# A change to a kernel

A Trainium2 kernel in raw Bass. Each change is traced through the code before it is run; then its result is given, and at the end why.

## The inputs

From the reference program:

~~~python
D_MODEL = 1024
BATCH = 1
SEQ = 512
DEPTH = 2
CHUNK = 64
Q_BLOCK = 128
N_EVEN = (DEPTH + 1) // 2
N_ODD = DEPTH // 2
CONV_WIDTH = D_MODEL // 2
CONV_KERNEL = 31
RWKV_WIDTH = D_MODEL // 2
RWKV_HEAD = 64
RWKV_HEADS = RWKV_WIDTH // RWKV_HEAD
DECAY_LORA = 64
AAA_LORA = 64
GATE_LORA = 160
RWKV_IN = 3 * RWKV_WIDTH + DECAY_LORA + AAA_LORA + GATE_LORA
EVEN_IN = 2 * CONV_WIDTH + RWKV_IN
DIFF_HEADS = 8
DIFF_HEAD_DIM = 64
DIFF_V_DIM = 2 * DIFF_HEAD_DIM
DIFF_WIDTH = DIFF_HEADS * DIFF_V_DIM
ROPE_DIM = DIFF_HEAD_DIM // 4
ROPE_THETA = 500000.0
PEER_HEADS = 8
PEER_KEYS = 128
PEER_EXPERTS = PEER_KEYS * PEER_KEYS
PEER_QDIM = 256
PEER_HALF = PEER_QDIM // 2
PEER_TOPK = 16
PEER_TOKEN_BLOCK = 128
NORM_EPS = 1e-6
LN_EPS = 1e-5
RWKV_GN_EPS = 64e-5
kernel_name = "hybrid_conv_rwkv7_diffattn_peer_trunk"
~~~

The reference program's inputs, by name, type and shape:

~~~text
x: float32 [1, 512, 1024]
c: float32 [1, 1024]
positions: int32 [1, 512]
ada_w: float32 [2, 1024, 6144]
ada_b: float32 [2, 6144]
norm_mix_g: float32 [2, 1024]
norm_ffn_g: float32 [2, 1024]
hyb_w_in: float32 [1, 1024, 2848]
conv_w: float32 [1, 31, 512]
conv_b: float32 [1, 512]
conv_ln_g: float32 [1, 512]
conv_ln_b: float32 [1, 512]
rwkv_mu: float32 [1, 1824]
rwkv_w0: float32 [1, 512]
rwkv_w2: float32 [1, 64, 512]
rwkv_a0: float32 [1, 512]
rwkv_a2: float32 [1, 64, 512]
rwkv_g2: float32 [1, 160, 512]
rwkv_k_k: float32 [1, 512]
rwkv_k_a: float32 [1, 512]
rwkv_r_k: float32 [1, 8, 64]
rwkv_ln_g: float32 [1, 512]
rwkv_ln_b: float32 [1, 512]
hyb_w_out: float32 [1, 1024, 1024]
diff_w_qkv: float32 [1, 1024, 3072]
diff_lq1: float32 [1, 64]
diff_lk1: float32 [1, 64]
diff_lq2: float32 [1, 64]
diff_lk2: float32 [1, 64]
diff_subln_g: float32 [1, 128]
diff_w_out: float32 [1, 1024, 1024]
peer_w_q: float32 [2, 1024, 2048]
peer_subkeys: float32 [2, 2, 128, 128]
peer_u: float32 [2, 16384, 1024]
peer_v: float32 [2, 16384, 1024]
final_g: float32 [1024]
~~~

## The kernel

This version passes the check below. Parts that the changes do not touch are left out, as marked.

~~~python
import math
from contextlib import ExitStack
import numpy as np
import concourse.bass as bass
from concourse import mybir
F32 = mybir.dt.float32
I32 = mybir.dt.int32
U32 = mybir.dt.uint32
ALU = mybir.AluOpType
ACT = mybir.ActivationFunctionType
AX = mybir.AxisListType
P = 128
D = 1024
S = 512
KD = D // P
TB = S // P
COLS = 512
RING = 2
PAGE = 2048
PAGES = 14
TILES = 4
CONV_K = 31
EVEN_IN = 2848
HEAD = 64
CH = 64
NC = S // CH
DIFF_HEADS = 8
HALF_ROPE = 8
ROPE_THETA = 500000.0
KEYS = 128
TOPK = 16
PEER_HEADS = 8
SLOTS = PEER_HEADS * TOPK
EXPERTS = KEYS * KEYS
GROUP = 8
# ... lines 36 to 39 left out
class Core:
    def __init__(self, nc, stack, A):
        self.nc, self.stack, self.A = nc, stack, A
        self.open_sems = []
        self.turns_sp, self.turns_pe, self.turns_act, self.turns_dve, self.turns_pool = (
            stack.enter_context(nc.semaphore("turns_" + n)) for n in ("sp", "pe", "act", "dve", "pool"))
        self.x = self.sb("x_res", [P, TB, D])
        self.h = self.sb("h_tok", [P, TB, D])
        self.hT = self.sb("h_chan", [P, KD, S])
        self.mod = self.sb("mod_rows", [P, 6, D])
        self.gain = self.sb("gain_row", [P, D])
        self.pages = self.sb("pages", [P, PAGES, PAGE])
        self.ident = self.sb("ident", [P, P])
        self.small = self.sb("small", [P, 64])
        self.cond = self.sb("cond", [P, KD, P])
        self.rows = self.sb("c_rows", [P, 1, P])
        self.psum = stack.enter_context(nc.psum_tensor("banks", [P, 8, COLS], F32))
    def sb(self, name, shape, dtype=F32):
        return self.stack.enter_context(self.nc.sbuf_tensor(name, shape, dtype))
    def sem(self, name):
        self.open_sems.append(self.nc.alloc_semaphore(name))
        return self.open_sems[-1]
# ... lines 62 to 64 left out
            def _(pool):
                self.nc.clear_and_free_semaphores(self.open_sems)
        self.open_sems = []
    def page(self, first, count=1):
        return self.pages[:, first:first + count, :].rearrange("p a b -> p (a b)")
# ... lines 70 to 73 left out
def over(ap, shape, axis):
    return ap.unsqueeze(axis).broadcast_to(shape)
def row(vec):
    return vec.unsqueeze(0).broadcast_to([P, vec.shape[0]])
def setup(core, stream):
    nc, A = core.nc, core.A
    c_loaded, ident_steps = core.sem("c_loaded"), core.sem("ident_steps")
    core.x_loaded = core.sem("x_loaded")
    x_loaded = core.x_loaded
    with nc.Block() as block:
        @block.sync
        def _(sp):
            sp.dma_start(core.rows[0:KD, 0, :], A["c"].rearrange("a (k p) -> (a k) p", p=P)).then_inc(c_loaded, 16)
            stream.start(sp)
            sp.dma_start(core.mod[:, :, :].rearrange("p a b -> p (a b)"), row(A["ada_b"][0])).then_inc(x_loaded, 16)
            sp.dma_start(core.x[:, :, :], A["x"][0].rearrange("(b p) d -> p b d", p=P)).then_inc(x_loaded, 16)
            sp.wait_ge(c_loaded, 16)
        @block.gpsimd
        def _(pool):
            pool.memset(core.ident[:, :], 0.0).then_inc(ident_steps, 1)
            pool.wait_ge(ident_steps, 1)
            pool.affine_select(out=core.ident[:, :], in_=core.ident[:, :], compare_op=ALU.not_equal, fill=1.0,
                               base=0, pattern=[[-1, P]], channel_multiplier=1).then_inc(ident_steps, 1)
            pool.wait_ge(ident_steps, 2)
def columns(core, name, cols, rows, blocks):
    nc = core.nc
    loaded, cleared, turned = core.sem(name + "_loaded"), core.sem(name + "_cleared"), core.sem(name + "_turned")
    count = sum(len(b) for b in blocks)
    with nc.Block() as block:
        @block.vector
        def _(dve):
            dve.memset(rows[:, :, :], 0.0).then_inc(cleared, 1)
            dve.wait_ge(turned, len(blocks))
            for b in range(len(blocks)):
                dve.tensor_copy(cols[:, b, :], core.psum[:, b, 0:P])
        @block.sync
        def _(sp):
            sp.wait_ge(cleared, 1)
            for b, parts in enumerate(blocks):
                for first, src in parts:
                    sp.dma_start(rows[first:first + src.shape[0], b, 0:src.shape[1]], src).then_inc(loaded, 16)
        @block.tensor
        def _(pe):
            pe.wait_ge(loaded, 16 * count)
# ... lines 118 to 127 stand in the diff
    def start(self, sp):
        for s in range(RING):
            self.load(sp, s, s, COLS)
def weight_stream(core, stream, product, evacuate, engine="vector", first_wait=None):
    name = stream.name
    chunk_done, half_free = core.sem(name + "_chunk_done"), core.sem(name + "_half_free")
    reader_turns = core.turns_dve if engine == "vector" else core.turns_act
    n_cols = stream.w.shape[2]
    pairs = n_cols // COLS // RING
    rest = [(c, min(COLS, n_cols - c * COLS)) for c in range(pairs * RING, (n_cols + COLS - 1) // COLS)]
    with core.nc.Block() as block:
        @block.sync
        def _(sp):
            def load(c, s, width):
                sp.wait_ge(chunk_done, c + 1)
                sp.sem_inc(core.turns_sp, 1)
                stream.load(sp, c, s, width)
            if pairs > 1:
                with sp.Fori(1, pairs) as i:
                    for s in range(RING):
                        load(i * RING + s, s, COLS)
            for c, width in rest:
                load(c, c % RING, width)
        @block.tensor
        def _(pe):
            pe.sem_inc(chunk_done, RING)
            def multiply(c, i, s, width):
                pe.wait_ge(stream.loaded[s], (i + 1) * 16)
                pe.wait_ge(half_free, c + 1)
                product(pe, s, width).then_inc(chunk_done, 1)
# ... lines 158 to 162 left out
        def reader(e):
            e.sem_inc(half_free, RING)
            if first_wait is not None:
                e.wait_ge(first_wait[0], first_wait[1])
            def read(c, s, width):
                e.wait_ge(chunk_done, c + RING + 1)
# ... lines 169 to 189 left out
def channel_products(core, rhs):
# ... lines 191 to 206 left out
def first_adaln(core, stream):
    silu_done, turned = core.sem("c_silu_done"), core.sem("c_turned")
    column = core.small[:, 0:KD]
    with core.nc.Block() as block:
        @block.tensor
        def _(pe):
            pe.transpose(core.psum[:, 0, 0:KD], core.rows[0:KD, 0, :], core.ident[0:KD, 0:KD]).then_inc(turned, 1)
        @block.scalar
        def _(act):
            act.wait_ge(turned, 1)
            act.activation(column, core.psum[:, 0, 0:KD], ACT.Silu).then_inc(silu_done, 1)
        @block.vector
        def _(dve):
            dve.wait_ge(silu_done, 1)
            dve.tensor_copy(core.cond[:, :, :], over(column, [P, KD, P], 2))
    mod = core.mod[:, :, :].rearrange("p a b -> p (a b)")
    def evacuate(dve, c, s, width):
        cols = bass.ds(c * COLS, COLS)
        dve.tensor_tensor(mod[:, cols], core.psum[:, TB * s, :], mod[:, cols], ALU.add)
    weight_stream(core, stream, adaln_products(core, stream), evacuate, first_wait=(core.x_loaded, 32))
def norm(core, name, g, shift=None, scale=None, stream=None, late=None):
    nc = core.nc
    g_loaded, squares, var_ready, root, block_done, turned, late_done = (
        core.sem(f"{name}_{n}") for n in
# ... lines 231 to 234 left out
    with nc.Block() as block:
        @block.sync
        def _(sp):
            sp.dma_start(core.gain[:, :], row(g)).then_inc(g_loaded, 16)
            if late is not None:
                sp.dma_start(late[0], late[1]).then_inc(late_done, 16)
            if stream is not None:
                stream.start(sp)
            if late is not None:
                sp.wait_ge(late_done, 16)
# ... lines 245 to 285 left out
        def _(pe):
            for k in range(KD):
                for b in range(TB):
                    last = pe.transpose(core.psum[:, k, b * P:(b + 1) * P], core.h[:, b, k * P:(k + 1) * P],
                                        core.ident[:, :])
                last.then_inc(turned, 1)
        @block.vector
        def _(dve):
            for k in range(0, KD, 2):
                dve.wait_ge(turned, k + 1)
                dve.tensor_copy(core.hT[:, k, :], core.psum[:, k, :])
        @block.scalar
        def _(act):
            for k in range(1, KD, 2):
                act.wait_ge(turned, k + 1)
                act.copy(core.hT[:, k, :], core.psum[:, k, :])
def residual(core, stream, gate):
    tmp = core.page(4).rearrange("p (a b) -> p a b", a=TB)
    def evacuate(dve, c, s, width):
        cols = bass.ds(c * COLS, COLS)
        for b in range(TB):
            dve.tensor_tensor(tmp[:, b, :], core.psum[:, TB * s + b, :], gate[:, cols], ALU.mult)
        dve.drain()
        for b in range(TB):
            dve.tensor_tensor(core.x[:, b, cols], core.x[:, b, cols], tmp[:, b, :], ALU.add)
    weight_stream(core, stream, token_products(core, core.hT), evacuate)
Z_VALUE, Z_GATE, Z_R, Z_K, Z_V, Z_LOW = range(4, 10)
MU_ROWS = 15
VECTORS = ["rwkv_w0", "rwkv_a0", "rwkv_k_k", "rwkv_k_a", "rwkv_r_k", "rwkv_ln_g", "rwkv_ln_b",
           "conv_b", "conv_ln_g", "conv_ln_b"]
def even_in(core, stream):
    z = core.page(4, 6).rearrange("p (a b) -> p a b", b=S)
    def evacuate(act, c, s, width):
        for j in range((width + P - 1) // P):
            m = min(P, width - j * P)
            act.copy(z[0:m, bass.ds(c * TILES + j, 1), :].squeeze(1), core.psum[0:m, TB * s + j, :])
    weight_stream(core, stream, channel_products(core, core.hT), evacuate, engine="scalar")
def even_parameters(core, own):
    nc, A = core.nc, core.A
    cols = own.enter_context(nc.sbuf_tensor("even_cols", [P, 2, P], F32))
    rows = core.page(0).rearrange("p (a b) -> p a b", b=P)[:, 0:2, :]
    mu = A["rwkv_mu"][0]
    full = (MU_ROWS - 1) * P
    parts = [(0, mu[0:full].rearrange("(a b) -> a b", b=P)), (MU_ROWS - 1, mu[full:].unsqueeze(0))]
# ... lines 330 to 335 left out
    def par(name, tile):
        at = tile if name == "mu" else MU_ROWS + VECTORS.index(name) * TILES + tile
# ... lines 338 to 341 left out
def conv_module(core, par, tap, later):
# ... lines 343 to 353 left out
    ring = core.page(10, 4).rearrange("p (s k n) -> p s k n", s=RING, k=KD)
# ... lines 355 to 361 left out
    chunk_done, row_ready = core.sem("later_chunk_done"), core.sem("later_row_ready")
    with nc.Block() as block, ExitStack() as rows:
# ... lines 364 to 366 left out
        def _(sp):
            def load(c, s):
                cols = bass.ds(c * COLS, COLS)
                sp.dma_start(ring[:, s, :, :], ada_w[:, :, cols]).then_inc(w_loaded[s], 16)
                sp.dma_start(bias[0:1, s, :], ada_b[:, cols]).then_inc(b_loaded[s], 16)
# ... lines 372 to 390 left out
        def _(pool):
            pool.memset(one_row, 1.0)
            pool.memset(ones, 1.0 / COLS)
            pool.memset(u[:, :, 0:PAD], 0.0)
            pool.drain().then_inc(ones_set, 1)
        @block.scalar
        def _(act):
# ... lines 398 to 411 left out
            for t in range(TILES):
                act.wait_ge(normed, t + 1)
                act.activation(core.hT[:, t, :], acc[:, t, :], ACT.Silu, bias=par("conv_ln_b", t),
                               scale=par("conv_ln_g", t))
# ... lines 416 to 471 left out
    nc, A = core.nc, core.A
# ... lines 473 to 483 left out
    loaded, ones_set, mixed, low_act, w_sum, a_sum, g_sum, w_read, a_read = (
        core.sem("f_" + n) for n in
        ("loaded", "ones_set", "mixed", "low_act", "w_sum", "a_sum", "g_sum", "w_read", "a_read"))
    kk_sq, ss_sum, ss_read, root, cum_done, exps, rk_ready, rk_sum, kk_done, exp_read = (
        core.sem("f_" + n) for n in
        ("kk_sq", "ss_sum", "ss_read", "root", "cum_done", "exps", "rk_ready", "rk_sum", "kk_done", "exp_read"))
# ... lines 490 to 493 left out
        def _(sp):
            for dst, src in ((w2, A["rwkv_w2"][0]), (a2, A["rwkv_a2"][0]), (g2, A["rwkv_g2"][0][0:P, :]),
                             (g2b, A["rwkv_g2"][0][P:, :])):
                sp.dma_start(dst, src).then_inc(loaded, 16)
# ... lines 498 to 647 left out
        def _(pool):
            for n in range(2):
                half = slice(n * CH, (n + 1) * CH)
                pool.iota(bits[half, 0, :], [[0, CH]], base=0, channel_multiplier=1)
                pool.iota(bits[half, 1, :], [[1, CH]], base=0, channel_multiplier=0)
                pool.drain()
            pool.drain().then_inc(iotas, 1)
# ... lines 655 to 705 left out
def rwkv_inverse(core, level):
# ... lines 707 to 711 left out
    PER_BANK = COLS // CH
    GROUPS = TILES
    x_copied, masked, z_done, z_read, x_done, x_read = (
        core.sem("inv_" + n) for n in ("x_copied", "masked", "z_done", "z_read", "x_done", "x_read"))
    wide = "p (n t) -> p n t"
# ... lines 717 to 719 left out
        return dve.tensor_tensor(group(mT, g).rearrange(wide, t=CH), group(mabT, g).rearrange(wide, t=CH),
                                 at_level.broadcast_to([P, PER_BANK, CH]), ALU.mult)
# ... lines 722 to 802 left out
    state_ready, rhs_done, rhs_read, u_done, u_read, s_done, y_done, y_read = (
        core.sem("s_" + n) for n in
        ("state_ready", "rhs_done", "rhs_read", "u_done", "u_read", "s_done", "y_done", "y_read"))
# ... lines 806 to 849 left out
        def _(act):
            for c in range(NC):
                act.wait_ge(y_done, c + 1)
                act.copy(y[:, c, :, :], ps(4 + c % 2)).then_inc(y_read, 1)
# ... lines 854 to 892 left out
        def _(act):
            act.wait_ge(var_ready, 1)
            act.activation(stat[:, 1, :], stat[:, 1, :], ACT.Sqrt).then_inc(root, 1)
# ... lines 896 to 909 left out
        par, tap = even_parameters(core, own)
# ... lines 911 to 927 left out
    def evacuate(act, c, s, width):
        for b in range(TB):
            act.copy(qkv[:, b, bass.ds(c * COLS, COLS)], core.psum[:, TB * s + b, :])
    weight_stream(core, stream, token_products(core, core.hT), evacuate, engine="scalar")
def rotary(core):
    nc, A = core.nc, core.A
# ... lines 934 to 941 left out
    heads = qkv_view(core)[:, :, 0:2 * D].rearrange("p b (m f) -> p b m f", f=HEAD)
    part = [core.page(1)[:, k * maps * HALF_ROPE:(k + 1) * maps * HALF_ROPE]
            .rearrange("p (m f) -> p m f", f=HALF_ROPE) for k in range(4)]
    loaded, angles, sines = core.sem("rope_loaded"), core.sem("rope_angles"), core.sem("rope_sines")
    steps = np.arange(0, 2 * HALF_ROPE, 2, dtype=np.float32) / np.float32(2 * HALF_ROPE)
    freqs = np.float32(1.0) / np.power(np.float32(ROPE_THETA), steps)
    with nc.Block() as block:
        @block.sync
        def _(sp):
            with nc.allow_non_contiguous_dma("one position for each partition"):
                sp.dma_start(pos_i, A["positions"][0].rearrange("(b p) -> p b", p=P)).then_inc(loaded, 16)
        @block.vector
        def _(dve):
# ... lines 955 to 980 left out
            for b in range(TB):
                first, second = heads[:, b, :, 0:HALF_ROPE], heads[:, b, :, HALF_ROPE:2 * HALF_ROPE]
# ... lines 983 to 991 left out
        def _(act):
            act.wait_ge(angles, 1)
            act.activation(sin, sin, ACT.Sin)
            act.activation(cos, cos, ACT.Sin)
            act.drain().then_inc(sines, 1)
def turn_qk(core):
# ... lines 998 to 1000 left out
    turned, even_read, odd_read = core.sem("qk_turned"), core.sem("qk_even_read"), core.sem("qk_odd_read")
# ... lines 1002 to 1013 left out
        def _(dve):
            for t in range(0, tiles, 2):
                dve.wait_ge(turned, t + 1)
                dve.tensor_copy(qk[:, t, :], core.psum[:, t % 8, :]).then_inc(even_read, 1)
        @block.scalar
        def _(act):
            for t in range(1, tiles, 2):
                act.wait_ge(turned, t + 1)
                act.copy(qk[:, t, :], core.psum[:, t % 8, :]).then_inc(odd_read, 1)
def differential(core, lambda_init):
    nc, A = core.nc, core.A
# ... lines 1025 to 1041 left out
    scale = HEAD ** -0.5
    with nc.Block() as block:
        @block.sync
        def _(sp):
            for n, name in enumerate(("diff_lq1", "diff_lk1", "diff_lq2", "diff_lk2")):
                sp.dma_start(lam_rows[:, n, :], row(A[name][0])).then_inc(lam_loaded, 16)
# ... lines 1048 to 1062 left out
        def _(pe):
            def scores(head, i):
                n, j, keys = head * TB + i, i % 2, (i + 1) * P
# ... lines 1066 to 1110 left out
        def _(act):
            act.wait_ge(dots, 1)
            act.activation(dot, dot, ACT.Exp).then_inc(lam_exps, 1)
            act.sem_inc(scores_free, 2)
            act.sem_inc(turned_read, 2)
            def exps(head, i):
                n, j, keys = head * TB + i, i % 2, (i + 1) * P
                act.wait_ge(max_ready, n + 1)
                act.sem_inc(core.turns_act, 1)
# ... lines 1120 to 1123 left out
                act.sem_inc(scores_free, 1)
            def copy_turned(head, i):
                n, j = head * TB + i, i % 2
                act.wait_ge(turned, n + 3)
                act.sem_inc(core.turns_act, 1)
                act.wait_ge(out_done, n + 1)
                act.sem_inc(core.turns_act, 1)
# ... lines 1131 to 1142 left out
        def _(dve):
# ... lines 1144 to 1149 left out
            dve.drain().then_inc(dots, 1)
# ... lines 1151 to 1158 left out
            def maxima(head, i):
                n, j, keys = head * TB + i, i % 2, (i + 1) * P
# ... lines 1161 to 1166 left out
            def combine(head, i):
                n, j, keys = head * TB + i, i % 2, (i + 1) * P
# ... lines 1169 to 1180 left out
            def take_out(head, i):
# ... lines 1182 to 1184 left out
                dve.tensor_copy(core.h[:, i, bass.ds(head * P, P)], core.psum[:, 6 + j, 0:P]).then_inc(out_free, 1)
# ... lines 1186 to 1198 left out
def sub_norm(core, lambda_init, stream):
    nc, A = core.nc, core.A
# ... lines 1201 to 1205 left out
    g_loaded, var_ready, root = core.sem("sub_g_loaded"), core.sem("sub_var_ready"), core.sem("sub_root")
    with nc.Block() as block:
        @block.sync
        def _(sp):
            sp.dma_start(g, row(A["diff_subln_g"][0])).then_inc(g_loaded, 16)
            stream.start(sp)
        @block.vector
        def _(dve):
# ... lines 1214 to 1222 left out
            dve.tensor_scalar(g, g, 1.0 - lambda_init, None, ALU.mult)
            dve.drain()
            dve.tensor_tensor(o, o, over(stat, [P, groups, P], 2), ALU.mult)
            dve.drain()
            dve.tensor_tensor(o, o, over(g, [P, groups, P], 1), ALU.mult)
        @block.scalar
        def _(act):
            act.wait_ge(var_ready, 1)
            act.activation(stat, stat, ACT.Sqrt).then_inc(root, 1)
def odd_mixer(core, l, w_qkv):
    lambda_init = 0.8 - 0.6 * math.exp(-0.3 * l)
    w_out = Stream(core, "w_out1", core.A["diff_w_out"][0])
    qkv_products(core, w_qkv)
    rotary(core)
    turn_qk(core)
    differential(core, lambda_init)
    sub_norm(core, lambda_init, w_out)
    turn(core, "attention_out")
    residual(core, w_out, core.mod[:, 2, :])
# ... lines 1242 to 1285 stand in the diff
    dve.drain()
    for r in range(len(rows)):
        dve.max_index(index[r][:, 0:8], best[r][:, 0:8], rows[r])
        dve.match_replace(work[r], best[r][:, 0:8], rows[r], LEAST)
    dve.drain()
    for r in range(len(rows)):
        dve.max(best[r][:, 8:16], work[r])
    dve.drain()
# ... lines 1294 to 1332 stand in the diff
            else:
                dve.tensor_scalar(digit, top_at, TOPK - 1, None, ALU.bitwise_and)
# ... lines 1335 to 1488 stand in the diff
                bank = 2 * (b % 2)
                if b >= 2:
                    pe.wait_ge(y_read, b - 1)
# ... lines 1492 to 1502 stand in the diff
                        last.then_inc(v_used, 1)
                for half in range(2):
                    last = pe.matmul(core.psum[:, bank + half, :], zeros, core.h[:, 0, half * COLS:(half + 1) * COLS],
# ... lines 1506 to 1515 stand in the diff
        core.later = nc.dram_tensor("adaln_row1", (1, 6 * D), F32, kind="Internal").ap()
        ada0 = Stream(core, "ada0", A["ada_w"][0])
        setup(core, ada0)
        first_adaln(core, ada0)
        w_in = Stream(core, "w_in", A["hyb_w_in"][0])
        norm(core, "norm_mix0", A["norm_mix_g"][0], core.mod[:, 0, :], core.mod[:, 1, :], w_in)
        even_mixer(core, w_in)
        core.retire()
        mod = core.mod[:, :, :].rearrange("p a b -> p (a b)")
        later = core.later.broadcast_to([P, 6 * D])
        peer(core, 0, (mod[:, 0:5 * D], later[:, 0:5 * D]))
        core.retire()
        w_qkv = Stream(core, "qkv", A["diff_w_qkv"][0])
        norm(core, "norm_mix1", A["norm_mix_g"][1], core.mod[:, 0, :], core.mod[:, 1, :], w_qkv,
             late=(mod[:, 5 * D:], later[:, 5 * D:]))
        odd_mixer(core, 1, w_qkv)
        core.retire()
        peer(core, 1)
        core.retire()
        norm(core, "final", A["final_g"])
        stored = core.sem("stored")
        with nc.Block() as block:
            @block.sync
            def _(sp):
                sp.dma_start(out[0].rearrange("(b p) d -> p b d", p=P), core.h[:, :, :]).then_inc(stored, 16)
                sp.wait_ge(stored, 16)
# ... lines 1542 to 1546 left out
def kernel(**inputs):
# ... lines 1548 to 1550 left out
    arrays, A = {}, {}
    for name in _INS:
        a = np.ascontiguousarray(inputs[name])
        arrays[f"in_{name}"] = a
        A[name] = nc.dram_tensor(f"in_{name}", a.shape, mybir.dt.from_np(a.dtype), kind="ExternalInput").ap()
# ... lines 1556 to 1559 left out
~~~

## The check

Each version is built for the chip and then run in the instruction-level simulator with its race detector on. The run must end, and the outputs must be finite and agree with the reference within bounds. A version can fail by a data race, a semaphore race, a deadlock, NaN or inf, wrong values, a read of memory that it has not written, or a refusal by the build. The simulator fills memory that was never written with NaN and refuses most reads of bytes that still belong to an earlier tile.

## Change 1, to the kernel above

~~~diff
--- before.py
+++ after.py
@@ -118,10 +118,10 @@
             for b in range(len(blocks)):
                 pe.transpose(core.psum[:, b, 0:P], rows[:, b, :], core.ident[:, :]).then_inc(turned, 1)
 class Stream:
-    def __init__(self, core, name, w):
+    def __init__(self, core, name, w, first_page=0):
         self.core, self.name = core, name
         self.w = w.rearrange("(k p) n -> p k n", p=P)
-        self.ring = core.page(0, 4).rearrange("p (s k n) -> p s k n", s=RING, k=KD)
+        self.ring = core.page(first_page, 4).rearrange("p (s k n) -> p s k n", s=RING, k=KD)
         self.loaded = [core.sem(f"{name}_w_loaded{s}") for s in range(RING)]
     def load(self, sp, c, s, width):
         sp.dma_start(self.ring[:, s, :, 0:width], self.w[:, :, bass.ds(c * COLS, width)]).then_inc(self.loaded[s], 16)
@@ -1242,44 +1242,18 @@
 SIDES = 2 * PEER_HEADS
 LEAST = -3.0e38
 QUARTERS = 4
+QUARTER_SIDES = SIDES // QUARTERS
+QUARTER_SLOTS = SLOTS // QUARTERS
+QUARTER_GROUPS = QUARTER_SLOTS // GROUP
+LAG = 2
 def peer_views(core):
-    sel = core.page(12)[:, 0:2 * TB * SLOTS].rearrange("p (a b s) -> p a b s", a=2, b=TB)
-    return sel[:, 0, :, :].bitcast(U32), sel[:, 1, :, :]
-def peer_scores(core, l, stream):
-    nc, A = core.nc, core.A
-    name = f"peer{l}"
-    qT = core.page(4, 4).rearrange("p (a t) -> p a t", t=S)
-    def evacuate(act, c, s, width):
-        for j in range(TILES):
-            act.copy(qT[:, bass.ds(c * TILES + j, 1), :].squeeze(1), core.psum[:, TB * s + j, :])
-    weight_stream(core, stream, channel_products(core, core.hT), evacuate, engine="scalar")
-    keysT = core.page(1)[:, 0:2 * KEYS].rearrange("p (a b) -> p a b", a=2)
-    rows = core.page(0)[:, 0:2 * KEYS].rearrange("p (a b) -> p a b", a=2)
-    columns(core, name + "_keys", keysT, rows, [[(0, A["peer_subkeys"][l][side])] for side in range(2)])
-    scores = core.page(8, 4).rearrange("p (b n k) -> p b n k", b=TB, n=SIDES)
-    done, even_read, odd_read = (core.sem(f"{name}_{n}") for n in ("scored", "even_read", "odd_read"))
-    with nc.Block() as block:
-        @block.tensor
-        def _(pe):
-            for n in range(SIDES):
-                if n >= 8:
-                    pe.wait_ge((even_read, odd_read)[n % 2], (n - 8) // 2 + 1)
-                for b in range(TB):
-                    last = pe.matmul(core.psum[:, n % 8, b * P:(b + 1) * P], qT[:, n, b * P:(b + 1) * P],
-                                     keysT[:, n % 2, :], start=True, stop=True)
-                last.then_inc(done, 1)
-        @block.vector
-        def _(dve):
-            for n in range(0, SIDES, 2):
-                dve.wait_ge(done, n + 1)
-                dve.tensor_copy(scores[:, :, n, :], core.psum[:, n % 8, :].rearrange("p (b k) -> p b k", b=TB))\
-                   .then_inc(even_read, 1)
-        @block.scalar
-        def _(act):
-            for n in range(1, SIDES, 2):
-                act.wait_ge(done, n + 1)
-                act.copy(scores[:, :, n, :], core.psum[:, n % 8, :].rearrange("p (b k) -> p b k", b=TB))\
-                   .then_inc(odd_read, 1)
+    sel = core.page(12)[:, 0:2 * TB * SLOTS].rearrange("p (a n) -> p a n", a=2)
+    return sel[:, 0, :].bitcast(U32), sel[:, 1, :]
+def peer_keys(core, l):
+    keysT = core.page(13)[:, PAGE - 2 * KEYS:].rearrange("p (a b) -> p a b", a=2)
+    rows = core.page(13)[:, 0:2 * KEYS].rearrange("p (a b) -> p a b", a=2)
+    columns(core, f"peer{l}_keys", keysT, rows, [[(0, core.A["peer_subkeys"][l][side])] for side in range(2)])
+    return keysT
 def top16(dve, rows, work, best, index):
     for r in range(len(rows)):
         dve.max(best[r][:, 0:8], rows[r])
@@ -1294,39 +1268,37 @@
     for r in range(len(rows)):
         dve.max_index(index[r][:, 8:16], best[r][:, 8:16], work[r])
     dve.drain()
-def selection(core, l, dve, ready, exps):
+def selection(core, l, dve, selected):
     scores = core.page(8, 4).rearrange("p (b n k) -> p b (n k)", b=TB, n=SIDES)
     experts, gates = peer_views(core)
-    wide = core.hT[:, :, :].rearrange("p a b -> p (a b)")
-    cand, work = wide[:, 0:PAGE], wide[:, PAGE:2 * PAGE]
+    rows, heads, slots = QUARTER_SIDES, QUARTER_SIDES // 2, QUARTER_SLOTS
+    small = core.page(13)[:, 0:COLS]
+    cand, work = core.page(13)[:, COLS:2 * COLS], core.page(13)[:, 2 * COLS:3 * COLS]
     hot = work.rearrange("p (s i) -> p s i", i=TOPK)
-    parts = [core.page(13)[:, n * 256:(n + 1) * 256] for n in range(8)]
-    best, where = parts[0], parts[1].bitcast(U32)
-    wheref = parts[2]
-    top, top_at = parts[3][:, 0:SLOTS], parts[3][:, SLOTS:].bitcast(U32)
-    digit, digitf = parts[4][:, 0:SLOTS].bitcast(U32), parts[4][:, SLOTS:]
-    chosen = [parts[5][:, 0:SLOTS], parts[5][:, SLOTS:]]
-    iota16 = parts[6][:, 0:TOPK]
-    total = parts[7][:, 0:PEER_HEADS]
-    def rows_of(page, count):
-        return [page.rearrange("p (r k) -> p r k", r=count)[:, r, :] for r in range(count)]
+    best, where, wheref = small[:, 0:64], small[:, 64:128].bitcast(U32), small[:, 128:192]
+    top, top_at = small[:, 192:224], small[:, 224:256].bitcast(U32)
+    digit, digitf = small[:, 256:288].bitcast(U32), small[:, 288:320]
+    chosen = [small[:, 320:352], small[:, 352:384]]
+    iota16, total = small[:, 384:400], small[:, 400:400 + heads]
+    def rows_of(ap, count):
+        return [ap.rearrange("p (r k) -> p r k", r=count)[:, r, :] for r in range(count)]
     def by_head(ap):
-        return ap.rearrange("p (h s) -> p h s", h=PEER_HEADS)
-    def best_keys(b):
-        top16(dve, rows_of(scores[:, b, :], SIDES), rows_of(work, SIDES), rows_of(best, SIDES), rows_of(where, SIDES))
-        sides = best.rearrange("p (h m i) -> p h m i", h=PEER_HEADS, m=2)
-        dve.tensor_tensor(cand.rearrange("p (h i j) -> p h i j", h=PEER_HEADS, i=TOPK),
-                          over(sides[:, :, 0, :], [P, PEER_HEADS, TOPK, TOPK], 3),
-                          over(sides[:, :, 1, :], [P, PEER_HEADS, TOPK, TOPK], 2), ALU.add)
+        return ap.rearrange("p (h s) -> p h s", h=heads)
+    def choose(k):
+        b, quarter = k // QUARTERS, k % QUARTERS
+        own = slice(k * slots, (k + 1) * slots)
+        scored = scores[:, b, quarter * COLS:(quarter + 1) * COLS]
+        top16(dve, rows_of(scored, rows), rows_of(work, rows), rows_of(best, rows), rows_of(where, rows))
+        sides = best.rearrange("p (h m i) -> p h m i", h=heads, m=2)
+        dve.tensor_tensor(cand.rearrange("p (h i j) -> p h i j", h=heads, i=TOPK),
+                          over(sides[:, :, 0, :], [P, heads, TOPK, TOPK], 3),
+                          over(sides[:, :, 1, :], [P, heads, TOPK, TOPK], 2), ALU.add)
         dve.tensor_copy(wheref, where)
         dve.drain()
-    def best_pairs(b):
-        top16(dve, rows_of(cand, PEER_HEADS), rows_of(work, PEER_HEADS), rows_of(top, PEER_HEADS),
-              rows_of(top_at, PEER_HEADS))
-        dve.tensor_tensor(by_head(gates[:, b, :]), by_head(top),
-                          by_head(top)[:, :, 0:1].broadcast_to([P, PEER_HEADS, TOPK]), ALU.subtract)
-    def expert_numbers(b):
-        keys = wheref.rearrange("p (h m i) -> p h m i", h=PEER_HEADS, m=2)
+        top16(dve, rows_of(cand, heads), rows_of(work, heads), rows_of(top, heads), rows_of(top_at, heads))
+        dve.tensor_tensor(by_head(gates[:, own]), by_head(top),
+                          by_head(top)[:, :, 0:1].broadcast_to([P, heads, TOPK]), ALU.subtract)
+        keys = wheref.rearrange("p (h m i) -> p h m i", h=heads, m=2)
         for m in range(2):
             if m == 0:
                 dve.tensor_scalar(digit, top_at, 4, None, ALU.logical_shift_right)
@@ -1335,154 +1307,204 @@
             dve.drain()
             dve.tensor_copy(digitf, digit)
             dve.drain()
-            dve.tensor_tensor(hot, over(digitf, [P, SLOTS, TOPK], 2), over(iota16, [P, SLOTS, TOPK], 1),
+            dve.tensor_tensor(hot, over(digitf, [P, slots, TOPK], 2), over(iota16, [P, slots, TOPK], 1),
                               ALU.is_equal)
             dve.drain()
-            hot4 = hot.rearrange("p (h s) i -> p h s i", h=PEER_HEADS)
-            dve.tensor_tensor(hot4, hot4, over(keys[:, :, m, :], [P, PEER_HEADS, TOPK, TOPK], 2), ALU.mult)
+            hot4 = hot.rearrange("p (h s) i -> p h s i", h=heads)
+            dve.tensor_tensor(hot4, hot4, over(keys[:, :, m, :], [P, heads, TOPK, TOPK], 2), ALU.mult)
             dve.drain()
             dve.tensor_reduce(chosen[m], hot, AX.X, ALU.add)
             dve.drain()
         dve.scalar_tensor_tensor(chosen[0], chosen[0], float(KEYS), chosen[1], ALU.mult, ALU.add)
         dve.drain()
-        dve.tensor_scalar(experts[:, b, :], chosen[0], float(l * EXPERTS), None, ALU.add)
-        dve.drain().then_inc(ready, 1)
-    def normalise(b):
-        dve.wait_ge(exps, b + 1)
-        dve.tensor_reduce(total, by_head(gates[:, b, :]), AX.X, ALU.add)
+        dve.tensor_scalar(experts[:, own], chosen[0], float(l * EXPERTS), None, ALU.add)
+        dve.drain().then_inc(selected, QUARTER_GROUPS)
+    def normalise(k):
+        own = slice(k * slots, (k + 1) * slots)
+        dve.tensor_reduce(total, by_head(gates[:, own]), AX.X, ALU.add)
         dve.drain()
         dve.reciprocal(total, total)
         dve.drain()
-        dve.tensor_tensor(by_head(gates[:, b, :]), by_head(gates[:, b, :]), over(total, [P, PEER_HEADS, TOPK], 2),
-                          ALU.mult)
+        dve.tensor_tensor(by_head(gates[:, own]), by_head(gates[:, own]), over(total, [P, heads, TOPK], 2), ALU.mult)
         dve.drain()
-    return (best_keys, best_pairs, expert_numbers), normalise, iota16
-def peer_mix(core, l, late):
+    return choose, normalise, iota16
+def peer_mix(core, l, stream, keysT, late):
     nc, A = core.nc, core.A
     name = f"peer{l}_mix"
     experts, gates = peer_views(core)
+    scores = core.page(8, 4).rearrange("p (b n k) -> p b n k", b=TB, n=SIDES)
+    qT = scores[:, :, SIDES - TILES:, :].rearrange("p b n k -> p b (n k)")
     u_rows = core.page(0, 4).rearrange("p (s d) -> p s d", d=D)
     v_rows = core.page(4, 4).rearrange("p (s d) -> p s d", d=D)
     work = core.gain
     u_at = work[:, 0:2 * GROUP].bitcast(U32).rearrange("p (q s) -> p q s", q=2)
     v_at = work[:, 16:16 + 2 * GROUP].bitcast(U32).rearrange("p (q s) -> p q s", q=2)
-    dot_group = work[:, 32:32 + 2 * GROUP].rearrange("p (q s) -> p q s", q=2)
+    dot_group = work[:, 32:32 + GROUP]
+    iota_i = work[:, 48:48 + TOPK].bitcast(I32)
+    weight = work[:, 64:64 + 2 * QUARTER_SLOTS].rearrange("p (q s) -> p q s", q=2)
     zeros = work[:, 128:128 + P]
-    dots = work[:, 256:256 + 2 * SLOTS].rearrange("p (q s) -> p q s", q=2)
-    weight = work[:, 512:512 + 2 * SLOTS].rearrange("p (q s) -> p q s", q=2)
+    dots = work[:, 512:512 + TB * SLOTS]
     diag = core.page(12)[:, 2 * TB * SLOTS:].rearrange("p (s t) -> p s t", s=GROUP)
-    iota_i = work[:, 768:768 + TOPK].bitcast(I32)
     gate2 = core.mod[:, 5, :].rearrange("p (a b) -> p a b", a=2)
-    GROUPS = SLOTS // GROUP
+    ALL, BLOCK_GROUPS = TB * QUARTERS, SLOTS // GROUP
+    LAG_GROUPS = LAG * QUARTER_GROUPS
     u_loaded = [core.sem(f"{name}_u_loaded{s}") for s in range(GROUP)]
     v_loaded = [core.sem(f"{name}_v_loaded{s}") for s in range(GROUP)]
-    (u_free, v_used, at_staged, zero_set, iota_set, selected, exps, diag_ready, dots_ready, gelu_ready, weight_ready, y_done, y_read) = (core.sem(f"{name}_{n}") for n in (
-         "u_free", "v_used", "at_staged", "zero_set", "iota_set", "selected", "exps", "diag_ready", "dots_ready", "gelu_ready", "weight_ready",
-         "y_done", "y_read"))
+    (q_done, q_read, chunk_done, scored, scores_ready, scores_free,
+     u_free, v_used, at_staged, zero_set, iota_set, selected, diag_ready, dots_ready, gelu_ready, weight_ready,
+     y_done, y_read, late_done) = (core.sem(f"{name}_{n}") for n in (
+         "q_done", "q_read", "chunk_done", "scored", "scores_ready", "scores_free",
+         "u_free", "v_used", "at_staged", "zero_set", "iota_set", "selected", "diag_ready", "dots_ready",
+         "gelu_ready", "weight_ready", "y_done", "y_read", "late_done"))
     u_tab = A["peer_u"].rearrange("l e d -> (l e) d")
     v_tab = A["peer_v"].rearrange("l e d -> (l e) d")
-    steps = [(b if b < TB else None, b - 1 if b else None) for b in range(TB + 1)]
-    late_done = core.sem(name + "_late_done")
     with nc.Block() as block:
-        if late is not None:
-            @block.sync
-            def _(sp):
+        @block.sync
+        def _(sp):
+            for c in range(RING, QUARTERS):
+                sp.wait_ge(chunk_done, c - RING + 1)
+                stream.load(sp, c, c % RING, COLS)
+            if late is not None:
                 sp.dma_start(late[0], late[1]).then_inc(late_done, 16)
                 sp.wait_ge(late_done, 16)
         @block.gpsimd
         def _(pool):
             pool.iota(iota_i, [[1, TOPK]], base=0, channel_multiplier=0).then_inc(iota_set, 1)
             pool.memset(zeros, 0.0).then_inc(zero_set, 1)
-            staged = 0
-            for u_block, v_block in steps:
-                if u_block is not None:
-                    pool.wait_ge(selected, u_block + 1)
-                both = (u_block is not None) + (v_block is not None)
-                with pool.Fori(0, GROUPS // 2) as i:
-                    for q in range(2):
-                        group = i * 2 + q
-                        cols = bass.ds(group * GROUP, GROUP)
-                        if u_block is not None:
-                            pool.tensor_copy(u_at[:, q, :], experts[:, u_block, cols]).then_inc(at_staged, 1)
-                        if v_block is not None:
-                            pool.tensor_copy(v_at[:, q, :], experts[:, v_block, cols]).then_inc(at_staged, 1)
-                        pool.wait_ge(at_staged, (group + 1) * both + staged)
+            def gather(group, s, at, rows, table, free, loaded):
+                pool.wait_ge(free, group * GROUP + (s + 1))
+                pool.sem_inc(core.turns_pool, 1)
+                pool.indirect_dma_start(rows[:, s, :], None, table,
+                                        bass.IndirectOffsetOnAxis(ap=at[:, s:s + 1], axis=0)).then_inc(loaded[s], 16)
+            def rounds(pair, u_lead, with_v, staged):
+                both = (u_lead is not None) + with_v
+                for q in range(2):
+                    group = pair * 2 + q
+                    if u_lead is not None:
+                        u_group = pair * 2 + (q + u_lead)
+                        pool.wait_ge(selected, u_group + 1)
                         pool.sem_inc(core.turns_pool, 1)
-                        for s in range(GROUP):
-                            if u_block is not None:
-                                pool.wait_ge(u_free, group * GROUP + (u_block * SLOTS + s + 1))
-                                pool.sem_inc(core.turns_pool, 1)
-                                pool.indirect_dma_start(
-                                    u_rows[:, s, :], None, u_tab,
-                                    bass.IndirectOffsetOnAxis(ap=u_at[:, q, s:s + 1], axis=0)).then_inc(u_loaded[s], 16)
-                            if v_block is not None:
-                                pool.wait_ge(v_used, group * GROUP + (v_block * SLOTS + s + 1))
-                                pool.sem_inc(core.turns_pool, 1)
-                                pool.indirect_dma_start(
-                                    v_rows[:, s, :], None, v_tab,
-                                    bass.IndirectOffsetOnAxis(ap=v_at[:, q, s:s + 1], axis=0)).then_inc(v_loaded[s], 16)
-                staged += both * GROUPS
+                        pool.tensor_copy(u_at[:, q, :], experts[:, bass.ds(u_group * GROUP, GROUP)]).then_inc(at_staged, 1)
+                    if with_v:
+                        pool.tensor_copy(v_at[:, q, :], experts[:, bass.ds(group * GROUP, GROUP)]).then_inc(at_staged, 1)
+                    pool.wait_ge(at_staged, group * both + (both + staged))
+                    pool.sem_inc(core.turns_pool, 1)
+                    for s in range(GROUP):
+                        if u_lead is not None:
+                            gather(u_group, s, u_at[:, q, :], u_rows, u_tab, u_free, u_loaded)
+                        if with_v:
+                            gather(group, s, v_at[:, q, :], v_rows, v_tab, v_used, v_loaded)
+            lag, last = LAG_GROUPS // 2, TB * BLOCK_GROUPS // 2
+            with pool.Fori(0, lag) as pair:
+                rounds(pair, 0, False, 0)
+            with pool.Fori(0, last - lag) as pair:
+                rounds(pair, LAG_GROUPS, True, LAG_GROUPS)
+            with pool.Fori(last - lag, last) as pair:
+                rounds(pair, None, True, TB * BLOCK_GROUPS)
         @block.vector
         def _(dve):
-            pieces, normalise, iota16 = selection(core, l, dve, selected, exps)
+            choose, normalise, iota16 = selection(core, l, dve, selected)
+            def u_dots(k, first, last):
+                with dve.Fori(k * QUARTER_GROUPS + first, k * QUARTER_GROUPS + last) as group:
+                    for s in range(GROUP):
+                        dve.wait_ge(u_loaded[s], group * 16 + 16)
+                        dve.tensor_tensor_reduce(
+                            out=u_rows[:, s, :], in0=u_rows[:, s, :], in1=core.h[:, k // QUARTERS, :], scale=1.0,
+                            scalar=0.0, op0=ALU.mult, op1=ALU.add,
+                            accum_out=dot_group[:, s:s + 1]).then_inc(u_free, 1)
+                    dve.drain()
+                    dve.tensor_copy(dots[:, bass.ds(group * GROUP, GROUP)], dot_group)
+                    dve.drain()
+            def weigh(k):
+                own = slice(k * QUARTER_SLOTS, (k + 1) * QUARTER_SLOTS)
+                dve.wait_ge(gelu_ready, k + 1)
+                normalise(k)
+                dve.tensor_tensor(weight[:, k % 2, :], dots[:, own], gates[:, own], ALU.mult).then_inc(weight_ready, 1)
+            def add_block(b):
+                dve.wait_ge(y_done, b + 1)
+                y = core.psum[:, 2 * (b % 2):2 * (b % 2) + 2, :]
+                dve.tensor_tensor(y, y, gate2, ALU.mult)
+                dve.drain()
+                xb = core.x[:, b, :].rearrange("p (a b) -> p a b", a=2)
+                dve.tensor_tensor(xb, xb, y, ALU.add).then_inc(y_read, 1)
+                dve.drain()
             dve.sem_inc(u_free, GROUP)
             dve.wait_ge(iota_set, 1)
             dve.tensor_copy(iota16, iota_i)
-            for piece in pieces:
-                piece(0)
-            for u_block, v_block in steps:
-                for quarter in range(QUARTERS if u_block is not None else 0):
-                    par = u_block % 2
-                    with dve.Fori(quarter * GROUPS // QUARTERS // 2, (quarter + 1) * GROUPS // QUARTERS // 2) as i:
-                        for q in range(2):
-                            group = i * 2 + q
-                            for s in range(GROUP):
-                                dve.wait_ge(u_loaded[s], group * 16 + (u_block * GROUPS + 1) * 16)
-                                dve.tensor_tensor_reduce(
-                                    out=u_rows[:, s, :], in0=u_rows[:, s, :], in1=core.h[:, u_block, :], scale=1.0,
-                                    scalar=0.0, op0=ALU.mult, op1=ALU.add,
-                                    accum_out=dot_group[:, q, s:s + 1]).then_inc(u_free, 1)
-                            dve.drain()
-                            dve.tensor_copy(dots[:, par, bass.ds(group * GROUP, GROUP)], dot_group[:, q, :])
-                    if quarter < len(pieces) and u_block + 1 < TB:
-                        pieces[quarter](u_block + 1)
-                if u_block is not None:
-                    dve.drain().then_inc(dots_ready, 1)
-                    normalise(u_block)
-                    dve.wait_ge(gelu_ready, u_block + 1)
-                    dve.tensor_tensor(weight[:, par, :], dots[:, par, :], gates[:, u_block, :], ALU.mult)\
-                       .then_inc(weight_ready, 1)
-                if v_block is not None:
-                    dve.wait_ge(y_done, v_block + 1)
-                    y = core.psum[:, 2 * (v_block % 2):2 * (v_block % 2) + 2, :]
-                    dve.tensor_tensor(y, y, gate2, ALU.mult)
-                    dve.drain()
-                    xb = core.x[:, v_block, :].rearrange("p (a b) -> p a b", a=2)
-                    dve.tensor_tensor(xb, xb, y, ALU.add).then_inc(y_read, 1)
-                    dve.drain()
+            dve.wait_ge(scores_ready, 1)
+            choose(0)
+            for k in range(ALL):
+                u_dots(k, 0, QUARTER_GROUPS // 2)
+                if k:
+                    weigh(k - 1)
+                if k + 1 < ALL:
+                    if k + 1 < QUARTERS:
+                        dve.wait_ge(scores_ready, k + 2)
+                    choose(k + 1)
+                if k > QUARTERS and (k - LAG) % QUARTERS == 0:
+                    add_block((k - LAG) // QUARTERS - 1)
+                u_dots(k, QUARTER_GROUPS // 2, QUARTER_GROUPS)
+                dve.drain().then_inc(dots_ready, 1)
+            weigh(ALL - 1)
+            add_block(TB - 1)
         @block.scalar
         def _(act):
-            def exp_gates(b):
-                act.wait_ge(selected, b + 1)
-                act.activation(gates[:, b, :], gates[:, b, :], ACT.Exp).then_inc(exps, 1)
-            exp_gates(0)
-            for u_block, v_block in steps:
-                if v_block is not None:
-                    act.wait_ge(weight_ready, v_block + 1)
-                    with act.Fori(0, GROUPS) as group:
-                        for s in range(GROUP):
-                            act.wait_ge(v_used, group * GROUP + (v_block * SLOTS + s + 1))
-                            act.sem_inc(core.turns_act, 1)
-                            act.activation(diag[:, s, :], core.ident[:, :], ACT.Copy,
-                                           scale=weight[:, v_block % 2, bass.ds(group * GROUP + s, 1)])\
-                               .then_inc(diag_ready, 1)
-                if u_block is not None and u_block + 1 < TB:
-                    exp_gates(u_block + 1)
-                if u_block is not None:
-                    act.wait_ge(dots_ready, u_block + 1)
-                    act.activation(dots[:, u_block % 2, :], dots[:, u_block % 2, :], ACT.Gelu).then_inc(gelu_ready, 1)
+            act.sem_inc(q_read, TILES)
+            act.sem_inc(scores_free, 1)
+            with act.Fori(0, QUARTERS) as c:
+                for j in range(TILES):
+                    act.wait_ge(q_done, c * TILES + j + 1)
+                    act.sem_inc(core.turns_act, 1)
+                    act.copy(qT[:, j, :], core.psum[:, j, :]).then_inc(q_read, 1)
+                act.wait_ge(scored, c + 1)
+                act.sem_inc(core.turns_act, 1)
+                for j in range(TILES):
+                    act.copy(scores[:, :, bass.ds(c * TILES + j, 1), :].squeeze(2),
+                             core.psum[:, 4 + j, :].rearrange("p (b k) -> p b k", b=TB))
+                act.drain().then_inc(scores_ready, 1)
+                act.sem_inc(scores_free, 1)
+            def diagonals(k):
+                act.wait_ge(weight_ready, k + 1)
+                with act.Fori(0, QUARTER_GROUPS) as group:
+                    for s in range(GROUP):
+                        act.wait_ge(v_used, group * GROUP + (k * QUARTER_SLOTS + s + 1))
+                        act.sem_inc(core.turns_act, 1)
+                        act.activation(diag[:, s, :], core.ident[:, :], ACT.Copy,
+                                       scale=weight[:, k % 2, bass.ds(group * GROUP + s, 1)]).then_inc(diag_ready, 1)
+            for k in range(ALL):
+                own = slice(k * QUARTER_SLOTS, (k + 1) * QUARTER_SLOTS)
+                act.wait_ge(dots_ready, k + 1)
+                act.activation(gates[:, own], gates[:, own], ACT.Exp)
+                act.activation(dots[:, own], dots[:, own], ACT.Gelu)
+                act.drain().then_inc(gelu_ready, 1)
+                if k:
+                    diagonals(k - 1)
+            diagonals(ALL - 1)
         @block.tensor
         def _(pe):
+            with pe.Fori(0, QUARTERS // RING) as i:
+                for s in range(RING):
+                    c = i * RING + s
+                    pe.wait_ge(stream.loaded[s], i * 16 + 16)
+                    pe.sem_inc(core.turns_pe, 1)
+                    for j in range(TILES):
+                        pe.wait_ge(q_read, c * TILES + (j + 1))
+                        pe.sem_inc(core.turns_pe, 1)
+                        for d in range(KD):
+                            last = pe.matmul(core.psum[:, j, :], stream.ring[:, s, d, j * P:(j + 1) * P],
+                                             core.hT[:, d, :], start=(d == 0), stop=(d == KD - 1))
+                        last.then_inc(q_done, 1)
+                    pe.sem_inc(chunk_done, 1)
+                    pe.wait_ge(scores_free, c + 1)
+                    pe.sem_inc(core.turns_pe, 1)
+                    for j in range(TILES):
+                        pe.wait_ge(q_read, c * TILES + (j + 1 + TILES))
+                        pe.sem_inc(core.turns_pe, 1)
+                        for b in range(TB):
+                            last = pe.matmul(core.psum[:, 4 + j, b * P:(b + 1) * P], qT[:, j, b * P:(b + 1) * P],
+                                             keysT[:, j % 2, :], start=True, stop=True)
+                    last.then_inc(scored, 1)
+            pe.wait_ge(scores_free, QUARTERS + 1)
             pe.sem_inc(v_used, GROUP)
             pe.wait_ge(zero_set, 1)
             for b in range(TB):
@@ -1492,11 +1514,11 @@
                 for half in range(2):
                     pe.matmul(core.psum[:, bank + half, :], zeros, core.h[:, 0, half * COLS:(half + 1) * COLS],
                               start=True, stop=False)
-                with pe.Fori(0, GROUPS) as group:
+                with pe.Fori(b * BLOCK_GROUPS, (b + 1) * BLOCK_GROUPS) as group:
                     for s in range(GROUP):
-                        pe.wait_ge(v_loaded[s], group * 16 + (b * GROUPS + 1) * 16)
+                        pe.wait_ge(v_loaded[s], group * 16 + 16)
                         pe.sem_inc(core.turns_pe, 1)
-                        pe.wait_ge(diag_ready, group * GROUP + (b * SLOTS + s + 1))
+                        pe.wait_ge(diag_ready, group * GROUP + (s + 1))
                         for half in range(2):
                             last = pe.matmul(core.psum[:, bank + half, :], diag[:, s, :],
                                              v_rows[:, s, half * COLS:(half + 1) * COLS], start=False, stop=False)
@@ -1506,10 +1528,9 @@
                                      start=False, stop=True)
                 last.then_inc(y_done, 1)
 def peer(core, l, late=None):
-    w_q = Stream(core, f"peer{l}_q", core.A["peer_w_q"][l])
+    w_q = Stream(core, f"peer{l}_q", core.A["peer_w_q"][l], first_page=4)
     norm(core, f"norm_ffn{l}", core.A["norm_ffn_g"][l], core.mod[:, 3, :], core.mod[:, 4, :], w_q)
-    peer_scores(core, l, w_q)
-    peer_mix(core, l, late)
+    peer_mix(core, l, w_q, peer_keys(core, l), late)
 def trunk(nc, A, out):
     with ExitStack() as stack:
         core = Core(nc, stack, A)
~~~

### Trace

1. The diff, hunk by hunk.
- `Stream` gains `first_page`; the ring is four pages from there.
- New constants: QUARTER_SIDES 4, QUARTER_SLOTS 32, QUARTER_GROUPS 4, LAG 2. `peer_views` becomes flat: experts in page 12 [0:512], gates [512:1024]. `peer_scores` goes; `peer_keys` puts `rows` in page 13 [0:256] and `keysT` in [1792:2048].
- `selection` works per quarter k; `small`, `cand`, `work` take page 13 [0:512], [512:1024], [1024:1536].
- `selected` now rises by 4. `peer_mix` takes over the query products (banks 0-3), the scores (banks 4-7) and the ring reloads. `qT` lies on `scores[:, :, 12:16, :]`. New semaphores: `q_done`, `q_read`, `chunk_done`, `scored`, `scores_ready`, `scores_free`.
- The PE mixing loop counts groups 0 to 63.
- `peer` puts the `w_q` ring on pages 4-7, the pages of `v_rows`.

2. Layout and operands. `keysT` starts at 1792, above `work`, which ends at 1536. `rows` overlaps `small` but is finished in the `columns` block. In `gain`: `u_at` 0:16, `v_at` 16:32, `dot_group` 32:40, `iota_i` 48:64, `weight` 64:128, `zeros` 128:256, `dots` 512:1024, all disjoint and inside 1024. `diag` takes page 12 [1024:2048]. The query weight has 8 × 256 = 2048 columns, four chunks, which equals QUARTERS. PSUM is read only by ScalarE and VectorE, and each matmul writes at most 512 columns.

3. Waits lost with the removed blocks. The `weight_stream` call carried `loaded`, `half_free` and `chunk_done`; the score block carried `done`, `even_read`, `odd_read`; a block end separated ring use from `u_rows`. `q_read` replaces `half_free`, `scored` replaces `done`, `scores_free` replaces the two read counts. `chunk_done` changes form: `product(pe, s, width).then_inc(chunk_done, 1)` becomes `pe.sem_inc(chunk_done, 1)`.

4. Does SP reload a ring slot only after TensorE has read it? For c=2, SP runs `sp.wait_ge(chunk_done, c - RING + 1)`, value 1, then `stream.load(sp, 2, 0, COLS)`, which writes `ring[:, 0, :, 0:512]`. For c=3 it waits for 2 and writes slot 1. TensorE at c=0 issues 32 matmuls that read `stream.ring[:, 0, d, j*P:(j+1)*P]`; the last of each j carries `then_inc(q_done, 1)`. The next line is `pe.sem_inc(chunk_done, 1)`, attached to no matmul. The Trainium skill, "PSUM — Partial Sum Buffer", states that semaphore operations run on the sequencer, which waits only for earlier instructions to be dispatched, so such an increment is no completion signal. Do earlier waits on TensorE imply completion? They are `loaded[0] >= 16` and `q_read >= 1..4`; `act.sem_inc(q_read, TILES)` meets the latter with no copy done. At c=1 the waits `q_read >= 5..8` concern copies of chunk 0, not matmuls on slot 1. SP waits on nothing else, neither `q_done` nor `q_read`. The DMA write of chunk 2 and the matmul reads of chunk 0 in slot 0 are therefore unordered, and so are chunk 3 and chunk 1 in slot 1.

5. `stream.loaded[s]`. The second load into slot 0 is issued after `chunk_done >= 1`, which follows `pe.wait_ge(stream.loaded[s], i * 16 + 16)` at 16. Only one DMA per semaphore is in flight; trip i=1 waits for 32.

6. Banks 0-7 in the front part. Bank j at chunk c waits `q_read >= 4c+j+1`: at c=1, j=0 the value 5 is the copy of chunk 0 out of bank 0. Score matmuls wait `q_read >= 4c+j+5`, the copy into `qT[:, j, :]` of the same chunk (16+4 = 20 at the end, the total). Banks 4-7 wait `scores_free >= c+1`; that increment follows `act.drain().then_inc(scores_ready, 1)`, and a drain waits for the engine to be idle. ScalarE reads bank j while TensorE writes j+1, a different bank.

7. Is `qT` overwritten too early? ScalarE rewrites `qT` at c+1 after `act.wait_ge(scored, c + 1)`, raised by the last score matmul; the Trainium skill, "TensorE: Matmul & The Clock Gate", states that matmuls finish in program order. At c=3 sides 12-15 land on `qT` after `scored >= 4`. `choose(0)` reads sides 0-3 after `scores_ready >= 1`; `choose(1..3)` wait for 2, 3, 4, so `choose(3)` sees scores and not queries.

8. `v_rows` on the ring. The first v gather waits `v_used >= 1`. `pe.sem_inc(v_used, GROUP)` follows `pe.wait_ge(scores_free, QUARTERS + 1)`, value 5, reached after ScalarE saw `scored >= 4`. All ring reads precede that matmul, and both reloads were awaited at 32. The same wait frees banks 0-3 for the mixing sums.

9. Pool counts. lag = 4, last = 32. First loop: u groups 0-7, `at_staged` waits 1..8. Second loop: v groups 0-55, u groups 8-63, waits 2g+10, from 10 to 120. Third loop: groups 56-63, waits g+65, from 121 to 128; 8+112+8 = 128 agrees. `u_at[:, q]` is rewritten at group g+2, after the waits `u_free >= 8(g+1)+s+1` of group g+1, which mean VectorE consumed group g. `v_at` closes alike through `v_used`.

10. Can the lag deadlock? On trip k VectorE needs u groups 4k..4k+3; `selected >= 4k+1` comes from `choose(k)` on trip k-1. They travel with v groups 4k-8..4k-5, which need earlier v groups used, hence at most `diagonals(k-2)`. That needs `weigh(k-2)` and `dots_ready >= k`, both from trip k-1. At k=6 `add_block(0)` waits `y_done >= 1`: v group 15 travels with u group 23 of trip 5, and `diagonals(3)` follows Gelu 4. Blocks 1 and 2 come at k=10 and 14, block 3 after the loop. TensorE block 2 (group 32) needs `y_read >= 1` from k=6, block 3 needs 2 from k=10. No cycle forms.

11. VectorE and ScalarE hand-overs. `gates[:, own]` is written in `choose(k)` and `dots[:, own]` in `u_dots`, both before `dve.drain().then_inc(dots_ready, 1)`, which Exp and Gelu await. `weigh(k)` rewrites `weight[:, k % 2]` after `gelu_ready >= k+1`, a drain that follows `diagonals(k-2)`. The single `dot_group` has a drain on both sides of its copy. The late DMA writes `mod[:, 0:5D]`, while this block reads only row 5.

12. Weighing. Counts, layout and the lagged pipeline close in steps 5 to 11. One fault stands: step 4, the ring reload released by a bare `pe.sem_inc(chunk_done, 1)`. The missing order holds on every schedule and is met at the first chunk of the first `peer_mix`, before any gather. The forecast is a data race on ring slot 0 between SP's load of chunk 2 and the query matmuls of chunk 0.

Verdict before the run: it fails with a data race (chance of passing: 20 in 100).

### Result

The version failed with a data race.

~~~text
RaceCondition: Single-core race (core 0)
WRITE(pages) without proper synchronization with prior op READ(pages) which is PE instruction #2415, but this WRITE is only synchronized with PE instructions through #2409. The current op is SDMA packets on HWDGE queue of SP (qSPDynamicHW) engines 0,1,2,3,4,5,6,7,8,9,10,11,12,13,14,15 (#82 on engine 0).
Prior Instruction I-8127 :  PE Matmult out=[dt.float32@banks_set:[[4096, 128], [1, 512]]] in=[dt.float32@h_chan_set+2560:[[4096, 128], [1, 512]], dt.float32@pages_set+10752:[[28672, 128], [1, 128]]] start_tensor_calc=False stop_tensor_calc=False tile_size=(128, 128) tile_position=(0, 0) 
Current Instruction I-3375 :  SP DMACopy wait:S[peer0_mix_chunk_done]>=1 out=[dt.float32@pages_set+8192:[[28672, 128], [512, 8], [1, 512]]] in=[dt.float32@in_peer_w_q_set+1024:[[2048, 128], [262144, 8], [1, 512]]] queue=qSPDynamicHW mode=Copy oob_is_err=True cce_op=AluOpType.bypass single_packet=False ant_dge_precooked=True  update:S[peer0_q_w_loaded0]+=16
~~~

## Trying a fix

Step 4 found this fault. SP's DMA I-3375, into `pages_set+8192` (ring slot 0), waits only `peer0_mix_chunk_done` >= 1, the bare increment, which covers PE through #2409; matmul I-8127, PE #2415, still reads slot 0 at `pages_set+10752`. The reload needs matmul completion, which the attached `q_done` already signals.

~~~diff
--- before.py
+++ after.py
@@ -1351,8 +1351,8 @@
     u_loaded = [core.sem(f"{name}_u_loaded{s}") for s in range(GROUP)]
     v_loaded = [core.sem(f"{name}_v_loaded{s}") for s in range(GROUP)]
-    (q_done, q_read, chunk_done, scored, scores_ready, scores_free,
+    (q_done, q_read, scored, scores_ready, scores_free,
      u_free, v_used, at_staged, zero_set, iota_set, selected, diag_ready, dots_ready, gelu_ready, weight_ready,
      y_done, y_read, late_done) = (core.sem(f"{name}_{n}") for n in (
-         "q_done", "q_read", "chunk_done", "scored", "scores_ready", "scores_free",
+         "q_done", "q_read", "scored", "scores_ready", "scores_free",
          "u_free", "v_used", "at_staged", "zero_set", "iota_set", "selected", "diag_ready", "dots_ready",
          "gelu_ready", "weight_ready", "y_done", "y_read", "late_done"))
@@ -1363,5 +1363,5 @@
         def _(sp):
             for c in range(RING, QUARTERS):
-                sp.wait_ge(chunk_done, c - RING + 1)
+                sp.wait_ge(q_done, (c - RING + 1) * TILES)
                 stream.load(sp, c, c % RING, COLS)
             if late is not None:
@@ -1495,5 +1495,4 @@
                                              core.hT[:, d, :], start=(d == 0), stop=(d == KD - 1))
                         last.then_inc(q_done, 1)
-                    pe.sem_inc(chunk_done, 1)
                     pe.wait_ge(scores_free, c + 1)
                     pe.sem_inc(core.turns_pe, 1)
~~~

SP now waits for `q_done` 4 before chunk 2 and 8 before chunk 3. Each count is raised by the last matmul of a tile, and matmuls finish in order, so every read of the slot is over. Later increments follow the counted ones on TensorE, so the extra waiter adds no semaphore race, and no cycle forms. The remaining risk is a fault that this early stop hid, in the lagged gathers or the `gain` scratch; the traced counts make that less likely. Chance of passing: 82 in 100.

The patched version passed the check.

The run confirms that the `q_done` waits, 4 and 8, order both ring reloads and that no further fault shows in the simulator; the patched version was not run on a chip. The patch cures the fault. It gives up no part of the change and no needed overlap, since a slot is reloaded only once its own matmuls are done. The wait for 8, which guards slot 1, was not tested alone. The printed lines show no other slot released this way.

## Why change 1 failed

The rule is in the Trainium skill, "PSUM — Partial Sum Buffer": an increment on the engine instruction, or on a drain, signals completion; a bare one does not by itself. Before the change `weight_stream` released the slot with `product(pe, s, width).then_inc(chunk_done, 1)`; its bare `pe.sem_inc(chunk_done, RING)` is only a starting credit.

By the same rule a chip is exposed too: chunk 2 weights can land under unfinished chunk 0 matmuls and give wrong queries (not run).

The trace in hindsight. Step 4 decided it, and it holds.

The twin hazard in slot 1 (chunk 3 against chunk 1) is not reported; the repaired wait for 8 covers it. Step 2 took the width 2048 from the reference constants, and the row step of 2048 in I-3375 confirms it. Step 2 also assumed that the end of the `columns` block orders `rows` before `small`. The patched version leaves the code of steps 7 to 11 unchanged, and of step 6 too, so the simulator agrees with them; the chip is not run.

To carry over. When a buffer that one engine's compute instructions read is released for rewriting, check that the releasing semaphore is raised by `then_inc` on the last instruction that reads the buffer or a later engine instruction of that engine, or on a drain after it, or by an increment that stands behind such a drain or a wait that covers the reads. A standalone `sem_inc` placed after the reads does not by itself signal that they have finished.
